# A change to a kernel

A Trainium2 kernel in Tile. Each change is traced through the code before it is run; then its result is given, and at the end why.

## The inputs

From the reference program:

~~~python
D_MODEL = 1024
BATCH = 1
SEQ = 256
DEPTH = 1
CHUNK = 64
Q_BLOCK = 128
ATT_WIDTH = D_MODEL // 2
ATT_HEAD_DIM = 64
ATT_HEADS = ATT_WIDTH // (2 * ATT_HEAD_DIM)
LRU_WIDTH = D_MODEL - ATT_WIDTH
LRU_BLOCKS = 8
LRU_BLOCK_DIM = LRU_WIDTH // LRU_BLOCKS
LRU_C = 8.0
CONV_WIDTH = 4
IN_COLS = 3 * ATT_WIDTH + 2 * LRU_WIDTH
N_EXPERTS = 32
TOP_K = 4
D_EXPERT = D_MODEL
SWIGLU_LIMIT = 7.0
SWIGLU_ALPHA = 1.702
EXPERT_BLOCK = 256
ALPHA = (2.0 * DEPTH) ** 0.25
BETA = (8.0 * DEPTH) ** -0.25
LN_EPS = 1e-5
SUBLN_EPS = 1e-5
kernel_name = "hybrid_diffattn_rglru_moe_deepnorm"
~~~

The reference program's inputs, by name, type and shape:

~~~text
x: float32 [1, 256, 1024]
ln0_g: float32 [1024]
ln0_b: float32 [1024]
w_in: float32 [1, 1024, 2560]
conv_w: float32 [1, 4, 512]
conv_b: float32 [1, 512]
w_rg_a: float32 [1, 8, 64, 64]
b_rg_a: float32 [1, 8, 64]
w_rg_x: float32 [1, 8, 64, 64]
b_rg_x: float32 [1, 8, 64]
lru_lambda: float32 [1, 512]
lam_q1: float32 [1, 64]
lam_k1: float32 [1, 64]
lam_q2: float32 [1, 64]
lam_k2: float32 [1, 64]
subln_g: float32 [1, 128]
w_out: float32 [1, 1024, 1024]
ln1_g: float32 [1, 1024]
ln1_b: float32 [1, 1024]
w_router: float32 [1, 1024, 32]
b_router: float32 [1, 32]
w_gu: float32 [1, 32, 1024, 2048]
b_gu: float32 [1, 32, 2048]
w_down: float32 [1, 32, 1024, 1024]
b_down: float32 [1, 32, 1024]
ln2_g: float32 [1, 1024]
ln2_b: float32 [1, 1024]
~~~

## The kernel

This version passes the check below. Parts that the changes do not touch are left out, as marked.

~~~python
import math
from contextlib import ExitStack
import concourse.bass as bass
import concourse.tile as tile
from concourse import mybir
from concourse._compat import with_exitstack
from concourse.masks import make_identity
F32 = mybir.dt.float32
F32R = mybir.dt.float32r
I32 = mybir.dt.int32
AF = mybir.ActivationFunctionType
OP = mybir.AluOpType
AX = mybir.AxisListType
ENG = mybir.EngineType
P = 128
D = 1024
T = 256
NT = T // P
KT = D // P
H = 4
NE = 32
CAP = 64
OCAP = 32
ALPHA = 2.0 ** 0.25
EPS = 1e-5
LAM_INIT = 0.8 - 0.6 * math.exp(-0.0)
BIG = 1e30
NW1 = 6
NW2 = 3
# ... lines 30 to 38 stand in the diff
@with_exitstack
def trunk(ctx, tc, x, ln0_g, ln0_b, w_in, conv_w, conv_b, w_rg_a, b_rg_a, w_rg_x, b_rg_x,
          lru_lambda, lam_q1, lam_k1, lam_q2, lam_k2, subln_g, w_out, ln1_g, ln1_b,
          w_router, b_router, w_gu, b_gu, w_down, b_down, ln2_g, ln2_b, out, dbg=None, nexp=NE):
    nc = tc.nc
    ctx.enter_context(tc.manual_schedule(engines={ENG.PE}))
    V, A, PE, G, SP = nc.vector, nc.scalar, nc.tensor, nc.gpsimd, nc.sync
    PSUM = bass.MemoryType.PSUM
    def show(name, ap):
        if dbg and name in dbg:
            nc.gpsimd.dma_start(dbg[name], ap)
    keep = ctx.enter_context(tc.tile_pool(name="keep", bufs=1))
    wpool = ctx.enter_context(tc.tile_pool(name="wpool", bufs=NW1))
    sb, sa, sr = ExitStack(), ExitStack(), ExitStack()
    pb = sb.enter_context(tc.tile_pool(name="pb", bufs=1, side="right"))
    pr = sr.enter_context(tc.tile_pool(name="pr", bufs=1, side="right"))
    pa = sa.enter_context(tc.tile_pool(name="pa", bufs=1))
    s1p, s2p = ExitStack(), ExitStack()
    psp = s1p.enter_context(tc.tile_pool(name="psp", bufs=4, space=PSUM, side="right"))
    pss = s2p.enter_context(tc.tile_pool(name="pss", bufs=2, space=PSUM))
    wpool2 = []
    def f32(ap):
        return ap.bitcast(F32)
    def ps1(name):
        return psp.tile([P, 512], F32, tag="ps", name=name)
    def ps2(name):
        return pss.tile([P, 2, 512], F32, tag="sc", name=name)
    acc = [keep.tile([P, D], F32, name=f"acc{t}") for t in range(NT)]
    def kunit(t, name, shape=(P, D)):
        return keep.tile(list(shape), F32, tag=f"K{t}", name=name)
    def unit(tag, name, shape=(P, 4, T), dtype=F32):
        return pa.tile(list(shape), dtype, tag=tag, name=name)
    def wtile(name, pool=0):
        return (wpool, *wpool2)[pool].tile([P, 4096], F32, tag=f"w{pool}", name=name)
    def load_in(c, parts):
        w = wtile(f"win{c}").rearrange("p (j n) -> p j n", j=KT)
        src = w_in[0][:, c * 512:(c + 1) * 512].rearrange("(j p) n -> p j n", p=P)
        n = KT // parts
        for i in range(parts):
            SP.dma_start(w[:, i * n:(i + 1) * n], src[:, i * n:(i + 1) * n])
        return w
    def load_out(c):
        w = wtile(f"wout{c}").rearrange("p (j n) -> p j n", j=4)
        SP.dma_start(w, w_out[0][c * 512:(c + 1) * 512, :].rearrange("(j p) n -> p j n", p=P))
# ... lines 83 to 94 stand in the diff
    xt = [kunit(t, f"x{t}") for t in range(NT)]
# ... lines 96 to 126 stand in the diff
    SP.dma_start(wr, w_router[0].rearrange("(j p) e -> p j e", p=P))
    br = pb.tile([1, NE], F32, name="br")
    SP.dma_start(br, b_router)
    bgu = keep.tile([P, 512], F32, name="bgu")
    for q in range(4):
        SP.dma_start(bgu[q * 32:(q + 1) * 32, :], b_gu[0][:, q * 512:(q + 1) * 512])
    g1b = pb.tile([P, D], F32, name="g1b")
    b1b = pb.tile([P, D], F32, name="b1b")
    bcast(g1b, ln1_g)
    bcast(b1b, ln1_b)
    wout[1] = load_out(1)
    nchunk = [0]
    W = {}
    def load_chunk():
        i = nchunk[0]
        nchunk[0] += 1
        e, c = divmod(i, 6)
        if e >= nexp:
            return
        r = i % (NW1 + NW2 + NW3)
        w = wtile(f"we{e}_{c}", 0 if r < NW1 else 1 if r < NW1 + NW2 else 2)
        if c < 4:
            v = w.rearrange("p (j n) -> p j n", j=2)
            s = w_gu[0, e][c * 256:(c + 1) * 256, :].rearrange("(j p) n -> p j n", p=P)
            SP.dma_start(v, s)
        else:
            v = w.rearrange("p (g j n) -> p g j n", g=2, j=2)
            s = w_down[0, e].rearrange("(g c j p) n -> p g c j n", g=2, c=2, p=P)[:, :, c - 4]
            if e == nexp - 1 and c == 5:
                for j in range(2):
                    for g in range(2):
                        SP.dma_start(v[:, g, j], s[:, g, j])
            else:
                for g in range(2):
                    SP.dma_start(v[:, g], s[:, g])
        W[e, c] = v
    for _ in range(NW1):
        load_chunk()
    ident = keep.tile([P, P], F32, name="ident")
    make_identity(nc, ident)
    warm = keep.tile([P, 1], F32, name="warm")
    eps_t = keep.tile([P, 1], F32, name="eps_t")
    V.memset(eps_t, EPS)
    zero_t = keep.tile([P, 1], F32, name="zero_t")
    V.memset(zero_t, 0.0)
# ... lines 172 to 178 stand in the diff
           allow_small_or_imprecise_dtypes=True)
    before = pb.tile([P, P], F32, name="before")
    G.memset(before, 1.0)
    G.affine_select(out=before, in_=before, pattern=[[1, P]], compare_op=OP.is_gt, fill=0.0,
                    base=0, channel_multiplier=-1)
    iota2 = keep.tile([P, 2, CAP], F32, name="iota2")
    G.iota(iota2, pattern=[[0, 2], [1, CAP]], base=0, channel_multiplier=0,
           allow_small_or_imprecise_dtypes=True)
    def ln_finish(st, name, pool):
        mv = pool.tile([P, 2], F32, tag="mv", bufs=2, name=f"mv_{name}")
        V.bn_aggr(mv, st)
        rs = pool.tile([P, 1], F32, tag="rs", bufs=2, name=f"rs_{name}")
        i = A.activation(rs, mv[:, 1:2], AF.Sqrt, bias=eps_t, scale=1.0)
        V.reciprocal(rs, rs)
        return mv, rs, i
    def split(hi, src, lo, eng=None, act=True):
        if act:
            A.activation(hi, src, AF.Copy)
        else:
            V.tensor_copy(hi, src)
        (eng or V).tensor_sub(lo, src, f32(hi))
    def small_transpose(dst, src, ps, rows):
# ... lines 201 to 207 stand in the diff
            hi, lo = [t.rearrange("p (j n) -> p j n", j=2) for t in pieces(f"{c}_{jp}")]
            split(hi, win[c][:, 2 * jp:2 * jp + 2], lo, G if jp in LOP[c] else V)
# ... lines 210 to 226 stand in the diff
        for h in range(2):
            V.bn_stats(st[:, h], xt[t][:, h * 512:(h + 1) * 512])
        mv, rs, _ = ln_finish(st, f"ln0_{t}", pa)
# ... lines 230 to 237 stand in the diff
                A.activation(tmp[:, j], pst[k2][:, j], AF.Identity, bias=gb[:, 1, k:k + 1], scale=gb[:, 0, k:k + 1])
            else:
# ... lines 240 to 246 stand in the diff
        return (hi[:, j, ms], xh[:, k]), (hi[:, j, ms], xo[:, k]), (lo[:, j, ms], xh[:, k])
    def proj(c, ps, ks, ms=(0, 1, 2, 3)):
        for k in ks:
            for m in ms:
                for i, (a, b) in enumerate(passes(c, k // 2, k % 2, k, m)):
                    PE.matmul(ps[m // 2][:, m % 2], a, b, start=k == 0 and m % 2 == 0 and i == 0,
# ... lines 253 to 339 stand in the diff
    for h in range(2):
# ... lines 341 to 361 stand in the diff
        sc = ps2(f"sc{h}")
        for qt in range(NT):
            for m in range(2):
                ms = slice(m * 64, (m + 1) * 64)
                PE.matmul(sc[:, m, qt * P:qt * 256 + P], qT[ms, h, qt * P:(qt + 1) * P],
                          kT[ms, h, :P * (qt + 1)], start=True, stop=True)
        s = pa.tile([P, 2, 384], F32, tag="s", bufs=SB, name=f"s{h}")
        sm[h] = s
        V.scalar_tensor_tensor(s, distm[:, None, :].to_broadcast([P, 2, 384]), -(2.0 ** (-8.0 * (h + 1) / H)),
                               sc[:, :, :384], op0=OP.mult, op1=OP.add)
        mx = pa.tile([P, 2, 2], F32, tag="mx", bufs=2, name=f"mx{h}")
        zs = pa.tile([P, 2, 2], F32, tag="zs", bufs=2, name=f"zs{h}")
        for qt in range(NT):
            V.tensor_reduce(mx[:, qt], s[:, :, cols[qt]], axis=AX.X, op=OP.max, negate=True)
        for qt in range(NT):
            for m in range(2):
                sm["exp"] = A.activation(s[:, m, cols[qt]], s[:, m, cols[qt]], AF.Exp, bias=mx[:, qt, m:m + 1],
                                         scale=1.0, accum_out=zs[:, qt, m:m + 1])
        V.reciprocal(zs, zs)
        V.tensor_scalar(zs[:, :, 1], zs[:, :, 1], lam, None, op0=OP.mult)
        for qt in range(NT):
# ... lines 383 to 439 stand in the diff
    cwb = pb.tile([P, 2, NE], F32, name="cwb")
    G.tensor_mul(wrg, wr, gb1[:, 0, :, None].to_broadcast([P, KT, NE]))
# ... lines 442 to 459 stand in the diff
    reco = unit("B", "reco", dtype=F32R)
    with tc.issue_after(msq.ins):
        for h in range(2):
            hs = slice(2 * h, 2 * h + 2)
            A.activation(gl[:, hs], gps[h], AF.Gelu_apprx_tanh)
            V.tensor_mul(rec[:, hs], rec[:, hs], gl[:, hs])
            split(rech[:, hs], rec[:, hs], reco[:, hs])
    show("rec", rec)
    split_out(1)
    ps = ps2("cw_ps")[:, 0]
    PE.matmul(ps[:, :2 * NE], ones, wsum, start=True, stop=False, skip_group_check=True)
    PE.matmul(ps[:, NE:2 * NE], ones[0:1, :], br, start=False, stop=True, skip_group_check=True)
    V.tensor_copy(cwb, ps[:, :2 * NE].rearrange("p (a b) -> p a b", a=2))
    mix = [[ps1(f"mix{t}_{n}") for n in range(2)] for t in range(NT)]
    def out_mm(t, n, h, o, hl, first, last):
        ts, ns = slice(t * P, (t + 1) * P), slice(n * 512, (n + 1) * 512)
        for i, (a, b) in enumerate(((h[:, ts], hl[0][:, ns]), (o[:, ts], hl[0][:, ns]), (h[:, ts], hl[1][:, ns]))):
            PE.matmul(mix[t][n], a, b, start=first and i == 0, stop=last and i == 2)
    for j in range(4):
# ... lines 479 to 508 stand in the diff
    L, m8, rem = [], [], []
    def top4(t, ps, mv, rs):
        nm, lb = small("nm", t, 1), small("lb", t, NE)
        l, m, gt, eq, cs, r = (small(n, t, w) for n, w in
                               (("L", NE), ("m8", 8), ("gt", NE), ("eq", NE), ("cs", NE), ("rem", 2)))
        L.append(l), m8.append(m), rem.append(r)
        V.tensor_scalar(nm, mv[:, 0:1], rs, -1.0, op0=OP.mult, op1=OP.mult)
        V.scalar_tensor_tensor(lb, cwb[:, 0], nm, cwb[:, 1], op0=OP.mult, op1=OP.add)
        V.scalar_tensor_tensor(l, ps, rs, lb, op0=OP.mult, op1=OP.add)
        show(f"logits{t}", l)
        V.max(m, l)
        V.tensor_scalar(gt, l, m[:, 3:4], None, op0=OP.is_gt)
        V.tensor_reduce(r[:, 0:1], gt, axis=AX.X, op=OP.add)
        V.tensor_scalar(r[:, 0:1], r[:, 0:1], -1.0, 4.0, op0=OP.mult, op1=OP.add)
        V.tensor_scalar(eq, l, m[:, 3:4], None, op0=OP.is_equal)
        V.tensor_tensor_scan(cs, ones[:, :NE], eq, 0.0, op0=OP.mult, op1=OP.add)
        V.scalar_tensor_tensor(eq, cs, r[:, 0:1], eq, op0=OP.is_le, op1=OP.mult)
        V.tensor_add(sel[:, t], gt, eq)
    def normal(t, mv, rs):
        V.tensor_scalar(n1[t], acc[t], mv[:, 0:1], rs, op0=OP.subtract, op1=OP.mult)
        G.tensor_mul(acc[t], n1[t], g1b)
        G.tensor_add(acc[t], acc[t], b1b)
        show(f"x1_{t}", acc[t])
    out_rec(0, 0)
    residual(0, 0)
    out_rec(0, 1)
    residual(0, 1)
    mv0, rs0, _ = ln_finish(st1[0], "ln1_0", pb)
    out_rec(1, 0)
# ... lines 538 to 551 stand in the diff
    normal(1, mv1, rs1)
    pos = [ps1(f"pos{t}")[:, :NE] for t in range(NT)]
    PE.matmul(pos[0], before, sel[:, 0], start=True, stop=True)
    PE.matmul(pos[1], ones, sel[:, 0], start=True, stop=False)
    PE.matmul(pos[1], before, sel[:, 1], start=False, stop=True)
    for t in range(NT):
        V.scalar_tensor_tensor(posm[:, t], pos[t], 1.0, sel[:, t], op0=OP.add, op1=OP.mult)
        V.tensor_scalar(posm[:, t], posm[:, t], -1.0, None, op0=OP.add)
    with tc.issue_after(sq1.ins):
        for t in range(NT):
            V.tensor_scalar(m8[t][:, 4:5], m8[t][:, 0:1], -1.0, None, op0=OP.mult)
            A.activation(L[t], L[t], AF.Exp, bias=m8[t][:, 4:5], scale=1.0)
            V.tensor_mul(L[t], L[t], sel[:, t])
            V.tensor_reduce(rem[t][:, 1:2], L[t], axis=AX.X, op=OP.add)
            V.reciprocal(rem[t][:, 1:2], rem[t][:, 1:2])
            V.tensor_scalar(gate[:, t], L[t], rem[t][:, 1:2], None, op0=OP.mult)
    ps = ps1("cnt_ps")
    for t in range(NT):
        PE.matmul(ps[0:1, :NE], ones[:, 0:1], sel[:, t], start=t == 0, stop=t == NT - 1)
    cnt = keep.tile([1, NE], I32, name="cnt")
    cpad = keep.tile([1, NE + 2], F32, name="cpad")
    cmax = keep.tile([1, NE + 1], I32, name="cmax")
    V.memset(cpad, 0.0)
    V.tensor_copy(cnt, ps[0:1, :NE])
    V.tensor_copy(cpad[:, 1:NE + 1], ps[0:1, :NE])
    V.tensor_tensor(cmax, cpad[:, 0:NE + 1], cpad[:, 1:NE + 2], op=OP.max)
    show("gate", gate)
    show("posm", posm)
    show("cnt", cnt)
    sa.close()
# ... lines 582 to 588 stand in the diff
    loop = ExitStack()
    wpool2.append(ctx.enter_context(tc.tile_pool(name="wpool3", bufs=NW3, reuse_waits="tile")))
# ... lines 591 to 599 stand in the diff
        n = len(es) * width
        S = wk.tile([P, NT, n], F32, tag=f"S{tag}", bufs=bufs, name=f"S{es[0]}")
        for t in range(NT):
            for i in range(len(es)):
                eng.tensor_scalar(S[:, t, i * width:(i + 1) * width], iota2[:, 0, 0:width], pm[:, t, i:i + 1],
                                  None, op0=OP.is_equal)
        xg = wk.tile([P, KT, n], F32, tag=f"xg{tag}", bufs=bufs, name=f"xg{es[0]}")
        return S, xg
    def gather_mm(S, xg, half):
        n = S.shape[-1]
        ps = mc("xg_ps")
        ks = range(half * 4, half * 4 + 4)
        for k in ks:
            for t in range(NT):
                PE.matmul(ps[:, (k % 4) * n:(k % 4 + 1) * n], n1[t][:, k * P:(k + 1) * P], S[:, t],
                          start=t == 0, stop=t == NT - 1)
        for k in ks:
            o, s = xg[:, k], ps[:, (k % 4) * n:(k % 4 + 1) * n]
            g, b = gb1[:, 0, k:k + 1], gb1[:, 1, k:k + 1]
            if half:
                V.tensor_scalar(o, s, g, b, op0=OP.mult, op1=OP.add)
            else:
                A.activation(o, s, AF.Identity, bias=b, scale=g)
# ... lines 623 to 653 stand in the diff
        ps = mc(f"actT_ps{e}")
        for c in range(2):
            PE.transpose(ps[:, c * P:(c + 1) * P], g[:, (2 * b + c) * P:(2 * b + c + 1) * P], ident)
        A.activation(at, ps[:, :2 * P].rearrange("p (c n) -> p c n", c=2), AF.Copy)
    def gtile(e):
        return wk.tile([P, 512], F32, tag="g", name=f"g{e}")
    def down_mm(e, at, w, tag, bufs):
        ng = P // w
        n = D // ng
        nb = KT // ng
        ps = pdn.tile([P, 512], F32, tag="dn", name=f"y{e}")
        for c in range(nb):
            for q in range(ng):
                k = q * nb + c
                for g in range(ng):
                    PE.matmul(ps[g * w:(g + 1) * w, :n], at[:, c, q * w:(q + 1) * w],
                              W[e, 4 + k % 4 // 2][:, k // 4, k % 2, g * n:(g + 1) * n],
                              start=c == 0 and q == 0, stop=c == nb - 1 and q == ng - 1, skip_group_check=True)
        y = wk.tile([P, n], F32, tag="y" + tag, bufs=bufs, name=f"ysb{e}")
        A.activation(y, ps[:, :n], AF.Copy)
        return y
    def gate_t(e, w, pm, eng, tag, bufs):
        sg = wk.tile([P, NT, P], F32, tag="sgate" + tag, bufs=bufs, name=f"sgate{e}")
        for t in range(NT):
            if w == CAP:
                eng.tensor_scalar(sg[:, t], iota2.rearrange("p a b -> p (a b)"), pm[:, t, 0:1],
                                  gate[:, t, e:e + 1], op0=OP.is_equal, op1=OP.mult)
            else:
                for g in range(P // w):
                    eng.tensor_scalar(sg[:, t, g * w:(g + 1) * w], iota2[:, 0, 0:w], pm[:, t, 0:1],
                                      gate[:, t, e:e + 1], op0=OP.is_equal, op1=OP.mult)
        ps = mc(f"gt_ps{e}")
        for t in range(NT):
            PE.transpose(ps[:, t * P:(t + 1) * P], sg[:, t], ident)
        gt = wk.tile([P, T], F32, tag="gtT" + tag, bufs=bufs, name=f"gtT{e}")
        A.activation(gt, ps[:, :T], AF.Copy)
        return gt
    def combine(e, w, y, gt):
        n = y.shape[-1]
        for t in range(NT):
            for g0 in range(0, P // w, 2):
                pp = [mc(f"cb{e}_{t}_{g0 + g}") for g in range(2)]
                for g in range(2):
                    gs = slice((g0 + g) * w, (g0 + g + 1) * w)
                    PE.matmul(pp[g][:, :n], gt[gs, t * P:(t + 1) * P], y[gs, :], start=True, stop=True)
                for g in range(2):
                    ns = slice((g0 + g) * n, (g0 + g + 1) * n)
                    V.tensor_add(acc[t][:, ns], acc[t][:, ns], pp[g][:, :n])
    def shifted(e, i):
        pm = wk.tile([P, NT, 1], F32, tag="pm", name=f"pm{e}_{i}")
        V.tensor_scalar(pm, posm[:, :, e:e + 1], -float(CAP + i * OCAP), None, op0=OP.add)
        return pm
    def more_up(e, i, aof):
        S, xg = gather([e], OCAP, shifted(e, i), V, "o", 1)
        for half in range(2):
            gather_mm(S, xg, half)
        g = gtile(e)
        swiglu(e, gu_mm(e, xg, 0, OCAP), 0, g)
# ... lines 712 to 715 left out
    def levels(cv, f, e, aof):
        with tc.If(cv > CAP, preferred_fallthrough_block=False):
# ... lines 718 to 741 left out
    def start_acc():
# ... lines 743 to 745 left out
        for t in range(NT):
# ... lines 747 to 749 left out
            for n in range(2):
                ns = slice(n * 512, (n + 1) * 512)
# ... lines 752 to 761 left out
        ps = gu_mm(e, xgs[gi][1], gj * CAP, CAP)
# ... lines 763 to 775 left out
        at = wk.tile([P, 4, P], F32, tag="actT", name=f"actT{e}")
# ... lines 777 to 783 left out
    fin = ctx.enter_context(tc.tile_pool(name="fin", bufs=1, side="right", reuse_waits="tile"))
# ... lines 785 to 788 left out
    of = out.rearrange("b (t p) d -> p (b t) d", p=P)
    for t in range(NT):
# ... lines 791 to 793 left out
        mv, rs, _ = ln_finish(st, f"ln2_{t}", fin)
        for n in range(2):
            ns = slice(n * 512, (n + 1) * 512)
# ... lines 797 to 804 left out
def kernel(**inputs):
# ... lines 806 to 812 left out
    for name in _INS:
        a = _np.ascontiguousarray(inputs[name])
        arrays[f"in_{name}_dram"] = a
        args.append(nc.dram_tensor(f"in_{name}_dram", a.shape, _mybir.dt.from_np(a.dtype), kind="ExternalInput").ap())
    for i, (shape, dtype) in enumerate(_OUTS):
        dt = _mybir.dt.from_np(_np.dtype(dtype))
        args.append(nc.dram_tensor(f"out_{i}_dram", shape, dt, kind="ExternalOutput").ap())
# ... lines 820 to 823 left out
~~~

## The check

Each version is built for the chip and then run in the instruction-level simulator with its race detector on. The run must end, and the outputs must be finite and agree with the reference within bounds. A version can fail by a data race, a semaphore race, a deadlock, NaN or inf, wrong values, a read of memory that it has not written, or a refusal by the build. The simulator fills memory that was never written with NaN and refuses most reads of bytes that still belong to an earlier tile. Tile gives a tile its slot at its first write; tiles of one tag take their slots in the order in which the code first writes them, while other ready work may be reordered; a deadlock over slots is found when the kernel is built.

## Change 1, to the kernel above

~~~diff
--- before.py
+++ after.py
@@ -30,9 +30,9 @@
 NW3 = 1
 EARLY = 3
 NOF = (T - CAP) // OCAP
-WARM = 8
-SB = 3
-LOP = ((1, 3), (1, 3), (1, 3), (0, 3), (1, 3), (1, 3), (1, 3))
+WARM = (8, 6, 3, 8)
+SB = 4
+LOP = ((0, 2, 3), (1, 3), (1, 3), (0, 1, 3), (0, 1, 2, 3), (0, 2), (1,))
 RING = 1024
 TKW = dict(schedule_with_timeline_sim=True)
 GROUPS = [[e, e + 1] for e in range(0, NE, 2)]
@@ -83,12 +83,16 @@
         return w
     def bcast(tile, row):
         SP.dma_start(tile, row.to_broadcast([P, D]))
-    rows_d = pa.tile([16, P], F32, name="rows_d")
+    tmps = [pa.tile([P, 2, T], F32, tag="s", bufs=SB, name=f"xn{k2}") for k2 in range(SB)]
+    distm = pa.tile([P, 384], F32, name="distm")
+    lamt = unit("U4", "lamt", (1, 6, 64))
+    lamr, lam2 = lamt[:, 0:4], lamt[:, 4:6]
+    wg = unit("W", "wg", (P, 2, 4, P))
+    xo = unit("xo", "xo", (P, KT, T), F32R)
+    rows_d = pa.tile([16, P], F32, tag="rows", name="rows_d")
     rows_c = pa.tile([32, P], F32, name="rows_c")
-    rows_1 = pa.tile([16, P], F32, name="rows_1")
+    rows_1 = pa.tile([16, P], F32, tag="rows", name="rows_1")
     row_s = pa.tile([1, P], F32, name="row_s")
-    lamt = unit("U2", "lamt", (1, 6, 64))
-    lamr, lam2 = lamt[:, 0:4], lamt[:, 4:6]
     for i, r in enumerate((ln0_g, ln0_b)):
         SP.dma_start(rows_d[8 * i:8 * i + 8, :], r.rearrange("(k c) -> k c", c=P))
     xf = x.rearrange("b (t p) d -> p (b t) d", p=P)
@@ -96,31 +100,30 @@
     for t in range(NT):
         SP.dma_start(xt[t], xf[:, t])
     win, wout = {}, {}
-    win[3] = load_in(3, 4)
+    win[0] = load_in(0, 4)
+    win[1] = load_in(1, 2)
+    for i, l in enumerate((lam_q1, lam_k1, lam_q2, lam_k2)):
+        SP.dma_start(lamr[:, i, :], l)
+    win[3] = load_in(3, 2)
     SP.dma_start(rows_c[0:16, :], conv_w[0].rearrange("w (b c) -> (w b) c", c=P))
     SP.dma_start(rows_c[16:20, :], conv_b.rearrange("o (b c) -> (o b) c", c=P))
     SP.dma_start(rows_c[20:24, :], b_rg_a[0].rearrange("(b two) d -> b (two d)", two=2))
     SP.dma_start(rows_c[24:28, :], b_rg_x[0].rearrange("(b two) d -> b (two d)", two=2))
     SP.dma_start(rows_c[28:32, :], lru_lambda.rearrange("o (b c) -> (o b) c", c=P))
-    win[0] = load_in(0, 2)
-    wg = unit("W", "wg", (P, 2, 4, P))
     G.memset(wg, 0.0)
     for i, w in enumerate((w_rg_a, w_rg_x)):
         s = w[0].rearrange("(b two) c d -> two c b d", two=2)
         for g in range(2):
             SP.dma_start(wg[g * 64:(g + 1) * 64, i, :, g * 64:(g + 1) * 64], s[g])
+    for i, r in enumerate((ln1_g, ln1_b)):
+        SP.dma_start(rows_1[8 * i:8 * i + 8, :], r[0].rearrange("(k c) -> k c", c=P))
+    SP.dma_start(row_s, subln_g)
+    win[2] = load_in(2, 2)
     lnb = []
     for r, n, tag in ((ln0_g, "g0b", "A"), (ln0_b, "b0b", "B")):
         b = unit(tag, n, (P, D))
         bcast(b, r[None, :])
         lnb.append(b)
-    win[1] = load_in(1, 2)
-    for i, l in enumerate((lam_q1, lam_k1, lam_q2, lam_k2)):
-        SP.dma_start(lamr[:, i, :], l)
-    for i, r in enumerate((ln1_g, ln1_b)):
-        SP.dma_start(rows_1[8 * i:8 * i + 8, :], r[0].rearrange("(k c) -> k c", c=P))
-    SP.dma_start(row_s, subln_g)
-    win[2] = load_in(2, 2)
     win[4] = load_in(4, 2)
     wout[0] = load_out(0)
     wr = pb.tile([P, KT, NE], F32, name="wr")
@@ -172,7 +175,6 @@
     A.activation(warm, eps_t, AF.Sqrt)
     ones = keep.tile([P, P], F32, name="ones")
     G.memset(ones, 1.0)
-    distm = pa.tile([P, 384], F32, name="distm")
     G.iota(distm[:, 0:128], pattern=[[-1, 128]], base=0, channel_multiplier=1,
            allow_small_or_imprecise_dtypes=True)
     G.iota(distm[:, 128:384], pattern=[[-1, 256]], base=128, channel_multiplier=1,
@@ -201,7 +203,7 @@
         PE.matmul(ps[:, :rows], src, ident[:rows, :rows], start=True, stop=True)
         V.tensor_copy(dst, ps[:, :rows])
     def pieces(name):
-        return [pr.tile([P, 1024], F32R, tag=tag, bufs=4, name=f"{tag}{name}") for tag in ("hi", "lo")]
+        return [pr.tile([P, 1024], F32R, tag=tag, bufs=n, name=f"{tag}{name}") for tag, n in (("hi", 4), ("lo", 3))]
     halves = {}
     def split_in(c):
         for jp in range(4):
@@ -210,17 +212,24 @@
             halves[c, jp] = hi, lo
     def split_out(c):
         for j in range(4):
-            hi, lo = pieces(f"o{c}_{j}")
+            if (c, j) == (1, 3):
+                hi = pr.tile([P, 1024], F32R, tag="hi", bufs=4, name="hio1_3")
+                lo = keep.tile([P, D], F32R, tag="K1", name="loo1_3")
+            else:
+                hi, lo = pieces(f"o{c}_{j}")
             split(hi, wout[c][:, j], lo, G if j in LOP[5 + c] else V)
             halves[5 + c, j] = hi, lo
-    for i in range(WARM):
-        PE.matmul(ps2(f"warm{i}")[:, 0, :P], ident, ident, start=True, stop=True)
+    wps = [ps2(f"warm{i}")[:, 0] for i in range(2)]
+    def busy(n):
+        for i in range(n):
+            PE.matmul(wps[0][:, :P], ident, ident, start=True, stop=True)
+    busy(WARM[0])
     gb = pa.tile([P, 2, KT], F32, name="gb")
-    small_transpose(gb.rearrange("p r k -> p (r k)"), rows_d, ps2("gb_ps")[:, 0], 16)
+    small_transpose(gb.rearrange("p r k -> p (r k)"), rows_d, wps[1], 16)
+    busy(WARM[1])
     hold = pr.tile([P, 1024], F32R, tag="hi", bufs=4, name="hold")
     V.memset(f32(hold[:, 0:1]), 0.0)
     xh = pr.tile([P, KT, T], F32R, tag="xh", name="xh")
-    xo = unit("xo", "xo", (P, KT, T), F32R)
     pst = [psp.tile([P, 2, T], F32, tag="ps", name=f"xT{k2}") for k2 in range(4)]
     for t in range(NT):
         st = pa.tile([P, 2, 6], F32, tag="st", bufs=2, name=f"st0_{t}")
@@ -230,8 +239,9 @@
         V.tensor_scalar(xt[t], xt[t], mv[:, 0:1], rs, op0=OP.subtract, op1=OP.mult)
         for k in range(KT):
             PE.transpose(pst[k // 2][:, k % 2, t * P:(t + 1) * P], xt[t][:, k * P:(k + 1) * P], ident)
+        busy(WARM[2 + t])
     for k2 in range(4):
-        tmp = pa.tile([P, 2, T], F32, tag="s", bufs=SB, name=f"xn{k2}")
+        tmp = tmps[k2] if k2 < SB else pa.tile([P, 2, T], F32, tag="s", bufs=SB, name=f"xn{k2}")
         for j in range(2):
             k = 2 * k2 + j
             if k2 % 2 == 0:
@@ -240,7 +250,7 @@
                 V.tensor_scalar(tmp[:, j], pst[k2][:, j], gb[:, 0, k:k + 1], gb[:, 1, k:k + 1],
                                 op0=OP.mult, op1=OP.add)
         sl = slice(2 * k2, 2 * k2 + 2)
-        split(xh[:, sl], tmp, xo[:, sl], G if k2 == 3 else V, act=k2 % 2 == 1)
+        split(xh[:, sl], tmp, xo[:, sl], act=k2 % 2 == 0)
     def passes(c, jp, j, k, m):
         hi, lo = halves[c, jp]
         ms = slice(m * P, (m + 1) * P)
@@ -253,87 +263,17 @@
                               stop=k == KT - 1 and i == 2, skip_group_check=True)
     def pj(c):
         return [psp.tile([P, 2, T], F32, tag="ps", name=f"pj{c}_{h}") for h in range(2)]
-    split_in(3)
-    xl = unit("U1", "xl", (P, 4, T + 3))
-    V.memset(xl[:, :, 0:3], 0.0)
-    ps = pj(3)
-    proj(3, ps, range(KT))
-    for h in range(2):
-        A.activation(xl[:, 2 * h:2 * h + 2, 3:], ps[h], AF.Copy)
-    pc = pa.tile([P, 8, 4], F32, name="pc")
-    small_transpose(pc.rearrange("p r b -> p (r b)"), rows_c, ps2("pc_ps")[:, 0], 32)
     split_in(0)
-    for t in range(NT):
-        G.tensor_mul(acc[t], xt[t], lnb[0])
-        G.tensor_add(acc[t], acc[t], lnb[1])
-        show(f"xn{t}", acc[t])
-    xc = unit("U4", "xc")
-    for b in range(4):
-        V.tensor_scalar(xc[:, b], xl[:, b, 3:3 + T], pc[:, 3, b:b + 1], pc[:, 4, b:b + 1], op0=OP.mult, op1=OP.add)
-        for w in range(3):
-            V.scalar_tensor_tensor(xc[:, b], xl[:, b, w:w + T], pc[:, w, b:b + 1], xc[:, b],
-                                   op0=OP.mult, op1=OP.add)
-    show("xc", xc)
     qT = unit("U3", "qT")
     ps = pj(0)
     proj(0, ps, range(KT))
     for h in range(2):
         A.activation(qT[:, 2 * h:2 * h + 2], ps[h], AF.Copy, scale=0.125)
-    r_t = unit("A", "r_t")
-    i_t = unit("B", "i_t")
-    for which, dst, bi in ((0, r_t, 5), (1, i_t, 6)):
-        for h in range(2):
-            ps = psp.tile([P, 2, T], F32, tag="ps", name=f"gate{which}_{h}")
-            for m in range(2):
-                PE.matmul(ps[:, m], wg[:, which, 2 * h + m], xc[:, 2 * h + m], start=True, stop=True)
-            for m in range(2):
-                b = 2 * h + m
-                sig = A.activation(dst[:, b], ps[:, m], AF.Sigmoid, bias=pc[:, bi, b:b + 1])
-    csp = pa.tile([P, 4], F32, name="csp")
-    e1 = pa.tile([P, 4], F32, name="e1")
-    s1 = pa.tile([P, 4], F32, name="s1")
-    z1 = pa.tile([P, 4], F32, name="z1")
-    h1 = pa.tile([P, 4], F32, name="h1")
-    ncsp = pa.tile([P, 4], F32, name="ncsp")
-    lams = pa.tile([1, 2], F32, name="lams")
-    lam1 = pa.tile([1, 1], F32, name="lam1")
-    lam = pa.tile([P, 1], F32, name="lam")
-    V.scalar_tensor_tensor(e1, pc[:, 7], -1.0, pc[:, 7], op0=OP.mult, op1=OP.max)
-    V.tensor_mul(lam2, lamr[:, 0::2, :], lamr[:, 1::2, :])
-    V.tensor_reduce(lams, lam2, axis=AX.X, op=OP.add)
-    with tc.issue_after(sig.ins):
-        A.activation(e1, e1, AF.Exp, scale=-1.0)
-        A.activation(lams, lams, AF.Exp)
-    G.tensor_scalar(s1, e1, 2.0, None, op0=OP.add)
-    V.reciprocal(s1, s1)
-    G.tensor_mul(s1, s1, e1)
-    G.tensor_mul(z1, s1, s1)
-    G.memset(h1, 1.0 / 17)
-    for n in (15, 13, 11, 9, 7, 5, 3, 1):
-        G.tensor_mul(h1, h1, z1)
-        G.tensor_scalar(h1, h1, 1.0 / n, None, op0=OP.add)
-    G.tensor_mul(h1, h1, s1)
-    G.tensor_scalar(h1, h1, 2.0, None, op0=OP.mult)
-    G.tensor_scalar(csp, pc[:, 7], -1.0, 0.0, op0=OP.mult, op1=OP.max)
-    G.tensor_add(csp, csp, h1)
-    G.tensor_scalar(ncsp, csp, 8.0, None, op0=OP.mult)
-    G.tensor_scalar(csp, csp, -8.0, None, op0=OP.mult)
-    V.tensor_sub(lam1, lams[:, 0:1], lams[:, 1:2])
-    V.tensor_scalar(lam1, lam1, LAM_INIT, None, op0=OP.add)
-    V.scalar_tensor_tensor(distm, distm, -1.0, distm, op0=OP.mult, op1=OP.max)
-    G.memset(distm[0:64, 64:128], BIG)
-    G.memset(distm[0:64, 320:384], BIG)
-    th = kunit(0, "th", (P, 4, T))
-    a2 = kunit(1, "a2", (P, 4, T))
-    V.tensor_mul(i_t, i_t, xc)
-    with tc.issue_after(sig.ins):
-        for b in range(4):
-            A.activation(th[:, b], r_t[:, b], AF.Tanh, scale=ncsp[:, b:b + 1])
-        for b in range(4):
-            A.activation(r_t[:, b], r_t[:, b], AF.Exp, scale=csp[:, b:b + 1])
-    V.tensor_mul(a2, r_t, r_t)
-    V.scalar_tensor_tensor(th, a2, 1.0, th, op0=OP.add, op1=OP.mult)
     split_in(1)
+    for t in range(NT):
+        G.tensor_mul(acc[t], xt[t], lnb[0])
+        G.tensor_add(acc[t], acc[t], lnb[1])
+        show(f"xn{t}", acc[t])
     kT = unit("U1", "kT")
     ps = pj(1)
     proj(1, ps, range(KT))
@@ -341,21 +281,20 @@
         A.activation(kT[:, 2 * h:2 * h + 2], ps[h], AF.Copy)
     show("qT", qT)
     show("kT", kT)
+    lams = pa.tile([1, 2], F32, name="lams")
+    lam1 = pa.tile([1, 1], F32, name="lam1")
+    lam = pa.tile([P, 1], F32, name="lam")
+    V.tensor_mul(lam2, lamr[:, 0::2, :], lamr[:, 1::2, :])
+    V.tensor_reduce(lams, lam2, axis=AX.X, op=OP.add)
+    A.activation(lams, lams, AF.Exp)
+    V.tensor_sub(lam1, lams[:, 0:1], lams[:, 1:2])
+    V.tensor_scalar(lam1, lam1, LAM_INIT, None, op0=OP.add)
     ps = ps2("ps_lam")[:, 0]
     PE.matmul(ps[:, 0:1], ones[0:1, :], lam1, start=True, stop=True)
     V.tensor_copy(lam, ps[:, 0:1])
-    split_in(2)
-    v_sb = unit("U2", "v_sb", (P, NT, 512))
-    vps = [ps1(f"v{t}") for t in range(NT)]
-    def values(ks):
-        for k in ks:
-            hi, lo = halves[2, k // 2]
-            for t in range(NT):
-                ts = slice(t * P, (t + 1) * P)
-                for i, (a, b) in enumerate(((xh[:, k, ts], hi[:, k % 2]), (xo[:, k, ts], hi[:, k % 2]),
-                                            (xh[:, k, ts], lo[:, k % 2]))):
-                    PE.matmul(vps[t], a, b, start=k == 0 and i == 0, stop=k == KT - 1 and i == 2)
-    aT = unit("W", "aT", (P, H, 384))
+    V.scalar_tensor_tensor(distm, distm, -1.0, distm, op0=OP.mult, op1=OP.max)
+    G.memset(distm[0:64, 64:128], BIG)
+    G.memset(distm[0:64, 320:384], BIG)
     sm = {}
     cols = (slice(0, 128), slice(128, 384))
     def scores(h):
@@ -383,57 +322,134 @@
             V.tensor_scalar(s[:, 1, cols[qt]], s[:, 1, cols[qt]], zs[:, qt, 1:2], None, op0=OP.mult)
             V.scalar_tensor_tensor(s[:, 0, cols[qt]], s[:, 0, cols[qt]], zs[:, qt, 0:1], s[:, 1, cols[qt]],
                                    op0=OP.mult, op1=OP.subtract)
+    split_in(3)
+    xl = unit("U2", "xl", (P, 4, T + 3))
+    V.memset(xl[:, :, 0:3], 0.0)
+    xps = pj(3)
+    proj(3, xps, range(0, 1))
+    scores(0)
+    scores(1)
+    proj(3, xps, range(1, 3))
+    pc = pa.tile([P, 8, 4], F32, name="pc")
+    small_transpose(pc.rearrange("p r b -> p (r b)"), rows_c, ps1("pc_ps"), 32)
+    scores(2)
+    proj(3, xps, range(3, 5))
+    scores(3)
+    proj(3, xps, range(5, 8))
+    for h in range(2):
+        A.activation(xl[:, 2 * h:2 * h + 2, 3:], xps[h], AF.Copy)
+    split_in(2)
+    xc = unit("U4", "xc")
+    for b in range(4):
+        V.tensor_scalar(xc[:, b], xl[:, b, 3:3 + T], pc[:, 3, b:b + 1], pc[:, 4, b:b + 1], op0=OP.mult, op1=OP.add)
+        for w in range(3):
+            V.scalar_tensor_tensor(xc[:, b], xl[:, b, w:w + T], pc[:, w, b:b + 1], xc[:, b],
+                                   op0=OP.mult, op1=OP.add)
+    show("xc", xc)
+    csp = pa.tile([P, 4], F32, name="csp")
+    e1 = pa.tile([P, 4], F32, name="e1")
+    s1 = pa.tile([P, 4], F32, name="s1")
+    z1 = pa.tile([P, 4], F32, name="z1")
+    h1 = pa.tile([P, 4], F32, name="h1")
+    ncsp = pa.tile([P, 4], F32, name="ncsp")
+    V.scalar_tensor_tensor(e1, pc[:, 7], -1.0, pc[:, 7], op0=OP.mult, op1=OP.max)
+    A.activation(e1, e1, AF.Exp, scale=-1.0)
+    G.tensor_scalar(s1, e1, 2.0, None, op0=OP.add)
+    V.reciprocal(s1, s1)
+    G.tensor_mul(s1, s1, e1)
+    G.tensor_mul(z1, s1, s1)
+    G.memset(h1, 1.0 / 17)
+    for n in (15, 13, 11, 9, 7, 5, 3, 1):
+        G.tensor_mul(h1, h1, z1)
+        G.tensor_scalar(h1, h1, 1.0 / n, None, op0=OP.add)
+    G.tensor_mul(h1, h1, s1)
+    G.tensor_scalar(h1, h1, 2.0, None, op0=OP.mult)
+    G.tensor_scalar(csp, pc[:, 7], -1.0, 0.0, op0=OP.mult, op1=OP.max)
+    G.tensor_add(csp, csp, h1)
+    G.tensor_scalar(ncsp, csp, 8.0, None, op0=OP.mult)
+    G.tensor_scalar(csp, csp, -8.0, None, op0=OP.mult)
+    v_sb = unit("U2", "v_sb", (P, NT, 512))
+    vps = [ps1(f"v{t}") for t in range(NT)]
+    def values(ks):
+        for k in ks:
+            hi, lo = halves[2, k // 2]
+            for t in range(NT):
+                ts = slice(t * P, (t + 1) * P)
+                for i, (a, b) in enumerate(((xh[:, k, ts], hi[:, k % 2]), (xo[:, k, ts], hi[:, k % 2]),
+                                            (xh[:, k, ts], lo[:, k % 2]))):
+                    PE.matmul(vps[t], a, b, start=k == 0 and i == 0, stop=k == KT - 1 and i == 2)
+    aT = {}
     def weights_t(h):
+        if not aT:
+            aT[0] = unit("W", "aT", (P, H, 384))
         ps = ps1(f"aT{h}")
         for i in range(3):
             PE.transpose(ps[:, i * P:(i + 1) * P], sm[h][:, 0, i * P:(i + 1) * P], ident)
-        A.activation(aT[:, h], ps[:, :384], AF.Copy)
-    values((0, 1))
-    scores(0)
-    scores(1)
-    values((2, 3))
-    scores(2)
-    scores(3)
-    values((4, 5, 6, 7))
+        A.activation(aT[0][:, h], ps[:, :384], AF.Copy)
+    r_t = unit("A", "r_t")
+    i_t = unit("B", "i_t")
+    values((0, 1, 2))
+    for which, dst, bi in ((0, r_t, 5), (1, i_t, 6)):
+        for h in range(2):
+            ps = psp.tile([P, 2, T], F32, tag="ps", name=f"gate{which}_{h}")
+            for m in range(2):
+                PE.matmul(ps[:, m], wg[:, which, 2 * h + m], xc[:, 2 * h + m], start=True, stop=True)
+            for m in range(2):
+                b = 2 * h + m
+                with tc.issue_after(sm["exp"].ins):
+                    sig = A.activation(dst[:, b], ps[:, m], AF.Sigmoid, bias=pc[:, bi, b:b + 1])
+    values((3,))
+    weights_t(0)
+    weights_t(1)
+    values((4, 5))
+    weights_t(2)
+    weights_t(3)
+    values((6, 7))
     for t in range(NT):
         A.activation(v_sb[:, t], vps[t], AF.Copy)
-    with tc.issue_after(sm["exp"].ins):
+    split_in(4)
+    th = kunit(0, "th", (P, 4, T))
+    a2 = kunit(1, "a2", (P, 4, T))
+    V.tensor_mul(i_t, i_t, xc)
+    with tc.issue_after(sig.ins):
+        for b in range(4):
+            A.activation(th[:, b], r_t[:, b], AF.Tanh, scale=ncsp[:, b:b + 1])
+        for b in range(4):
+            aexp = A.activation(r_t[:, b], r_t[:, b], AF.Exp, scale=csp[:, b:b + 1])
+    V.tensor_mul(a2, r_t, r_t)
+    V.scalar_tensor_tensor(th, a2, 1.0, th, op0=OP.add, op1=OP.mult)
+    with tc.issue_after(aexp.ins):
         A.activation(th, th, AF.Sqrt)
     V.tensor_mul(th, th, i_t)
     rec = unit("U4", "rec")
     for b in range(4):
         V.tensor_tensor_scan(rec[:, b], r_t[:, b], th[:, b], 0.0, op0=OP.mult, op1=OP.add)
-    split_in(4)
     gps = pj(4)
     proj(4, gps, range(0, 2))
-    weights_t(0)
-    weights_t(1)
-    proj(4, gps, range(2, 3))
-    weights_t(2)
-    weights_t(3)
     gsub = pa.tile([P, 1], F32, name="gsub")
     gb1 = keep.tile([P, 2, KT], F32, name="gb1")
     ps = ps1("gb1_ps")
     small_transpose(gsub, row_s, ps, 1)
     V.tensor_scalar(gsub, gsub, 1.0 - LAM_INIT, None, op0=OP.mult)
-    small_transpose(gb1.rearrange("p r k -> p (r k)"), rows_1, ps, 16)
-    proj(4, gps, range(3, 4))
-    op = pss.tile([P, NT, H, P], F32, tag="sc", name="op")
+    small_transpose(gb1.rearrange("p r k -> p (r k)"), rows_1, ps1("gb1_ps"), 16)
     on = kunit(0, "on", (P, NT, H, P))
     ms = pa.tile([P, NT, H], F32, name="ms")
+    op = [ps2(f"op{qt}")[:, 0].rearrange("p (h c) -> p h c", h=H) for qt in range(NT)]
     for qt in range(NT):
         for h in range(H):
             for kt in range(qt + 1):
-                PE.matmul(op[:, qt, h], aT[:, h, (qt + kt) * P:(qt + kt + 1) * P], v_sb[:, kt, h * P:(h + 1) * P],
+                PE.matmul(op[qt][:, h], aT[0][:, h, (qt + kt) * P:(qt + kt + 1) * P], v_sb[:, kt, h * P:(h + 1) * P],
                           start=kt == 0, stop=kt == qt, skip_group_check=True)
-        for h in range(H):
-            A.activation(on[:, qt, h], op[:, qt, h], AF.Square, accum_out=ms[:, qt, h:h + 1])
-    msq = A.activation(ms, ms, AF.Sqrt, bias=eps_t, scale=1.0 / 128)
+    with tc.issue_after(aexp.ins):
+        for qt in range(NT):
+            for h in range(H):
+                A.activation(on[:, qt, h], op[qt][:, h], AF.Square, accum_out=ms[:, qt, h:h + 1])
+        msq = A.activation(ms, ms, AF.Sqrt, bias=eps_t, scale=1.0 / 128)
     V.reciprocal(ms, ms)
     for qt in range(NT):
         for h in range(H):
-            V.tensor_scalar(on[:, qt, h], op[:, qt, h], ms[:, qt, h:h + 1], None, op0=OP.mult)
-    proj(4, gps, range(4, 6))
+            V.tensor_scalar(on[:, qt, h], op[qt][:, h], ms[:, qt, h:h + 1], None, op0=OP.mult)
+    proj(4, gps, range(2, 6))
     wrg = pb.tile([P, KT, NE], F32, name="wrg")
     wrb = pb.tile([P, KT, NE], F32, name="wrb")
     wsum = pb.tile([P, 2, NE], F32, name="wsum")
@@ -442,18 +458,18 @@
     G.tensor_mul(wrb, wr, gb1[:, 1, :, None].to_broadcast([P, KT, NE]))
     V.tensor_reduce(wsum[:, 0], wrg.rearrange("p k e -> p e k"), axis=AX.X, op=OP.add)
     V.tensor_reduce(wsum[:, 1], wrb.rearrange("p k e -> p e k"), axis=AX.X, op=OP.add)
-    split_out(0)
-    proj(4, gps, range(6, 8), (0, 1))
-    atp = pss.tile([P, H, T], F32, tag="sc", name="atp")
     atth = unit("U1", "atth", dtype=F32R)
     atto = unit("U3", "atto", dtype=F32R)
     for hh in range(2):
-        for h in (2 * hh, 2 * hh + 1):
+        atp = ps2(f"atp{hh}")[:, 0].rearrange("p (h t) -> p h t", h=2)
+        for h in range(2):
             for qt in range(NT):
-                PE.transpose(atp[:, h, qt * P:(qt + 1) * P], on[:, qt, h], ident)
+                PE.transpose(atp[:, h, qt * P:(qt + 1) * P], on[:, qt, 2 * hh + h], ident)
         hs = slice(2 * hh, 2 * hh + 2)
-        A.activation(atth[:, hs], atp[:, hs], AF.Identity, bias=zero_t, scale=gsub)
-        V.scalar_tensor_tensor(atto[:, hs], atp[:, hs], gsub, f32(atth[:, hs]), op0=OP.mult, op1=OP.subtract)
+        A.activation(atth[:, hs], atp, AF.Identity, bias=zero_t, scale=gsub)
+        V.scalar_tensor_tensor(atto[:, hs], atp, gsub, f32(atth[:, hs]), op0=OP.mult, op1=OP.subtract)
+    split_out(0)
+    proj(4, gps, range(6, 8), (0, 1))
     proj(4, gps, range(6, 8), (2, 3))
     gl = kunit(1, "gl", (P, 4, T))
     rech = unit("A", "rech", dtype=F32R)
@@ -479,30 +495,42 @@
         for t in range(NT):
             for n in range(2):
                 out_mm(t, n, atth[:, j], atto[:, j], halves[5, j], j == 0, False)
-    def out_rec(t, n):
-        for j in range(4):
+    def out_rec(t, n, js=range(4)):
+        for j in js:
             out_mm(t, n, rech[:, j], reco[:, j], halves[6, j], False, j == 3)
+    pgu, begun = [], {}
+    def open_pgu():
+        pgu.append(ctx.enter_context(tc.tile_pool(name="pgu", bufs=4, space=PSUM, reuse_waits="tile")))
+    def begin_gu(e, w=CAP):
+        n = 2 * D * w // P
+        ps = [pgu[0].tile([P, 512], F32, tag="gu", name=f"h{e}_{b}") if w == CAP else
+              pdn.tile([P, 512], F32, tag="dn", name=f"h{e}") for b in range(n // 512)]
+        for b in range(n // 512):
+            for g in range(P // w):
+                q = (g * n + b * 512) // 512
+                PE.matmul(ps[b][g * w:(g + 1) * w], ident[:, 32 * q + e:32 * q + e + 1].to_broadcast([P, w]), bgu,
+                          start=True, stop=False, skip_group_check=True)
+        if w == CAP:
+            begun[e] = ps
+        return ps
     n1 = [kunit(t, f"n1_{t}") for t in range(NT)]
     rT = pr.tile([P, KT, T], F32, tag="xh", name="rT")
     sel = pb.tile([P, NT, NE], F32, name="sel")
     gate = keep.tile([P, NT, NE], F32, name="gate")
     posm = keep.tile([P, NT, NE], F32, name="posm")
     st1 = [pb.tile([P, 2, 6], F32, tag="st", bufs=2, name=f"st1_{t}") for t in range(NT)]
-    rps = {}
     def residual(t, n):
         ns = slice(n * 512, (n + 1) * 512)
         V.scalar_tensor_tensor(acc[t][:, ns], acc[t][:, ns], ALPHA, mix[t][n], op0=OP.mult, op1=OP.add)
         V.bn_stats(st1[t][:, n], acc[t][:, ns])
     def rows_t(t, n):
-        if t not in rps:
-            rps[t] = ps2(f"rT{t}")
+        ps = ps2(f"rT{t}_{n}")[:, 0] if t == 0 else ps1(f"rT{t}_{n}")
         for j in range(4):
             k = n * 4 + j
-            PE.transpose(rps[t][:, n, j * P:(j + 1) * P], acc[t][:, k * P:(k + 1) * P], ident)
-        A.activation(rT[:, n * 4:n * 4 + 4, t * P:(t + 1) * P],
-                     rps[t][:, n].rearrange("p (j n) -> p j n", j=4), AF.Copy)
-    def logits(t, ps):
-        for k in range(KT):
+            PE.transpose(ps[:, j * P:(j + 1) * P], acc[t][:, k * P:(k + 1) * P], ident)
+        A.activation(rT[:, n * 4:n * 4 + 4, t * P:(t + 1) * P], ps.rearrange("p (j n) -> p j n", j=4), AF.Copy)
+    def logits(t, ps, ks=range(KT)):
+        for k in ks:
             PE.matmul(ps, rT[:, k, t * P:(t + 1) * P], wrg[:, k], start=k == 0, stop=k == KT - 1)
     def small(tag, t, n):
         return pb.tile([P, n], F32, tag=tag, bufs=2, name=f"{tag}{t}")
@@ -538,14 +566,21 @@
     residual(1, 0)
     rows_t(0, 0)
     rows_t(0, 1)
-    out_rec(1, 1)
+    out_rec(1, 1, range(2))
+    lg = [ps1("lg0")[:, :NE]]
+    logits(0, lg[0])
+    out_rec(1, 1, range(2, 4))
     residual(1, 1)
     mv1, rs1, sq1 = ln_finish(st1[1], "ln1_1", pb)
-    lg = [ps1(f"lg{t}")[:, :NE] for t in range(NT)]
-    logits(0, lg[0])
     rows_t(1, 0)
+    s2p.close()
+    open_pgu()
+    begin_gu(0)
     rows_t(1, 1)
-    logits(1, lg[1])
+    lg.append(ps1("lg1")[:, :NE])
+    logits(1, lg[1], range(4))
+    logits(1, lg[1], range(4, 8))
+    begin_gu(1)
     top4(0, lg[0], mv0, rs0)
     top4(1, lg[1], mv1, rs1)
     normal(0, mv0, rs0)
@@ -582,7 +617,6 @@
     wpool2.append(ctx.enter_context(tc.tile_pool(name="wpool2", bufs=NW2, reuse_waits="tile")))
     for _ in range(NW2):
         load_chunk()
-    s2p.close()
     s1p.close()
     sr.close()
     sb.close()
@@ -591,9 +625,8 @@
     for _ in range(NW3):
         load_chunk()
     wk = loop.enter_context(tc.tile_pool(name="wk", bufs=2, side="right", reuse_waits="tile"))
-    pgu = loop.enter_context(tc.tile_pool(name="pgu", bufs=2, space=PSUM, reuse_waits="tile"))
-    pdn = loop.enter_context(tc.tile_pool(name="pdn", bufs=1, space=PSUM, reuse_waits="tile"))
-    pmc = loop.enter_context(tc.tile_pool(name="pmc", bufs=3, space=PSUM, reuse_waits="tile"))
+    pdn = loop.enter_context(tc.tile_pool(name="pdn", bufs=1, space=PSUM, reuse_waits="tile", side="right"))
+    pmc = loop.enter_context(tc.tile_pool(name="pmc", bufs=3, space=PSUM, reuse_waits="tile", side="right"))
     def mc(name):
         return pmc.tile([P, 512], F32, tag="mc", name=name)
     def gather(es, width, pm, eng, tag, bufs):
@@ -623,31 +656,25 @@
     def gu_mm(e, xg, o, w):
         ng = P // w
         n = 2 * D // ng
-        ps = (pgu.tile([P, n], F32, tag="gu", name=f"h{e}") if w == CAP else
-              pdn.tile([P, n], F32, tag="dn", name=f"h{e}"))
-        for b in range(n // 512):
-            for g in range(ng):
-                q = (g * n + b * 512) // 512
-                PE.matmul(ps[g * w:(g + 1) * w, b * 512:(b + 1) * 512],
-                          ident[:, 32 * q + e:32 * q + e + 1].to_broadcast([P, w]), bgu,
-                          start=True, stop=False, skip_group_check=True)
+        ps = begun.pop(e) if e in begun and w == CAP else begin_gu(e, w)
+        begun.pop(e, None)
         nb = n // 512
         order = [(k, b) for k in range(KT - 2) for b in range(nb)]
         order += [(k, b) for b in range(nb) for k in range(KT - 2, KT)]
         for k, b in order:
             for g in range(ng):
                 c0 = g * n + b * 512
-                PE.matmul(ps[g * w:(g + 1) * w, b * 512:(b + 1) * 512], xg[:, k, o:o + w],
+                PE.matmul(ps[b][g * w:(g + 1) * w], xg[:, k, o:o + w],
                           W[e, k // 2][:, k % 2, c0:c0 + 512],
                           start=False, stop=k == KT - 1, skip_group_check=True)
-        return ps[:, :n]
+        return ps
     def swiglu(e, ps, b, g):
         ns = slice(b * 256, (b + 1) * 256)
         l = wk.tile([P, 256], F32, tag="l", name=f"l{e}")
         s = wk.tile([P, 256], F32, tag="sg", name=f"sg{e}")
-        V.tensor_scalar(g[:, ns], ps[:, b * 512:(b + 1) * 512:2], 7.0, None, op0=OP.min)
+        V.tensor_scalar(g[:, ns], ps[b][:, 0::2], 7.0, None, op0=OP.min)
         A.activation(s, g[:, ns], AF.Sigmoid, scale=1.702)
-        V.tensor_scalar(l, ps[:, b * 512 + 1:(b + 1) * 512:2], 7.0, -7.0, op0=OP.min, op1=OP.max)
+        V.tensor_scalar(l, ps[b][:, 1::2], 7.0, -7.0, op0=OP.min, op1=OP.max)
         V.scalar_tensor_tensor(l, l, 1.0, g[:, ns], op0=OP.add, op1=OP.mult)
         V.tensor_mul(g[:, ns], l, s)
     def act_t(e, g, b, at):
~~~

### Trace

1. Hunks in order.
 - Constants: `WARM` becomes a tuple, `SB` goes 3 to 4, and `LOP` has new G/V assignments, still 7 entries.
 - Inputs: `tmps`, `distm`, `wg`, `xo` are declared early; `lamt` moves from U2 to U4; `rows_d` and `rows_1` share tag `rows`. The load order becomes win0, 1, 3, 2, 4.
 - `pieces`: `lo` goes from 4 buffers to 3. `split_out(1)` at j=3 puts its lo in K1.
 - Warm-up goes into `wps`, with `busy(n)`.
 - Body reorder: q, k, lam, proj 3 mixed with scores, conv, values mixed with gates and `weights_t`, recurrence, `op` and `atp` split into two tiles each.
 - Tail: `rows_t` on single tiles, `s2p` closed early, `pgu` with 4 one-bank tiles, `begin_gu` for experts 0 and 1, `pdn` and `pmc` on the right side.

2. Does tag `rows` (one slot) stall SP for ever? `rows_1`'s DMA waits for the release of `rows_d`, whose last reader is the `gb` `small_transpose` on PE. Before it PE has only `busy(8)`, which needs `ident`. `rows_d` comes from the first DMAs, and `ident` is built on chip. Nothing there needs a DMA behind `rows_1`. No cycle.

3. Tag `s`, 4 slots. First writes are xn0..xn3, then s0..s3. Every `tmps[k2]` ends its life at its `split`. s0..s3 stay until `weights_t(h)`, four tiles in four slots. `k2 < SB` always holds, so no fifth tile appears.

4. Shared `pa` tags, by first write.
 - U4: lamt, xc, rec. lamt's last read is the reduce into `lams`, before xc. xc's last reads are the gate matmuls and `V.tensor_mul(i_t, i_t, xc)`, before the scans write rec.
 - U2: xl, v_sb. xl ends with the conv, and the v copies come later.
 - U1: kT, atth. U3: qT, atto. Both first occupants end with the scores.
 - W: wg, aT. aT is created inside the first `weights_t`; on PE that follows `values((3,))`, hence follows all gate matmuls reading wg.
 - A: g0b, r_t, rech. B: b0b, i_t, reco. g0b and b0b end with the acc operations on G.

5. `lo` with three slots. Projection 0: lo0_3 needs lo0_0 free, which happens after k=0,1 of `proj(0,...)`. Those need only hi0_0, lo0_0, xh and xo. Projection 3 is the tight one: `proj(3, xps, range(0, 1))` uses k=0, then scores 0 and 1 come before k=1. Could those scores wait on something behind lo3_3? LOP[3]=(0,1,3) puts lo3_3 on G, and the distm memsets are on G too. sc0 and sc1 need two `sc` slots: ps_lam holds one until the V copy to lam, and the other is free. Their matmuls do not read distm. So PE reaches k=1 and lo3_0 goes free without them. Only sc2 needs sc0 evacuated, and that lies after k=1,2.

6. Output splits. The lo order is lo4_0..3, loo0_0..3, loo1_0..2. loo0_3 needs loo0_0's `out_mm` for j=0, which needs all four mix slots. Those need gps evacuated by Gelu; Gelu is after msq, which depends on op, aT and v_sb, is queued after aexp, and needs th out of K0 for `on`. Then `out_rec(0, 0)` reads j=0..3 of group 6 together: four hi slots, three lo slots and K1. K1's order is x1, a2, gl, loo1_3, n1_1. gl is freed by the multiply into rec; n1_1 is written by `normal(1)`, after `out_rec(1,1)` has read loo1_3. loo1_3 is F32R, is written by `tensor_sub` over 1024 columns, and is read under `halves[6, 3]`. The names match.

7. PSUM `ps`, four banks. xT0-3, then pj0 and pj1 pairs, pj3 pair plus pc_ps, then v0, v1 held while gates and aT0..3 pass through the other two. Sigmoids are queued on ACT after the last exp of `scores(3)`, whose matmuls are already issued on PE. Then the pj4 pair plus two `gb1_ps` makes four. Mix takes all four. After `residual(0,*)` two are free: lg0 takes one, rT1_0 another; mix10's goes to rT1_1; lg1 gets mix11's or rT1_0's. lg0 stays until `top4(0)`. pos and cnt follow on freed banks. No request outruns supply.

8. PSUM `sc`, two slots: warm0, warm1, ps_lam, sc0..sc3, op0, op1, atp0, atp1, cw_ps, rT0_0, rT0_1. op0 and op1 are freed by the V scaling into `on`, before the atp transposes that read `on`. `[:, 0]` gives 512 columns: 4×128 for op, 2×256 for atp. Shapes agree with `atth[:, hs]`.

9. Accumulation flags. `proj` starts at k=0, even m, i=0; that clears the bank's bits, and the odd m then overwrites. The Trainium skill's PSUM page states this per bank and quadrant. The split k ranges interleave only with other banks. In op, each h group finishes before the next h starts in the same bank. `logits(1)` in two halves starts at k=0 and stops at k=7. `out_rec(1, 1)` in halves stays in mix[1][1], with lg0 in its own bank.

10. `s2p.close()` then `pgu`. pss held the left four banks. Could pgu overlap psp? psp is `side="right"`, four banks, so pgu's 4×1 fits on the left. Readers of rT0_0 and rT0_1 are ACT copies; the first pgu write goes through Tile's release tracking. After `s1p.close()`, pdn 1 and pmc 3 fill the right four: 8 in total.

11. `begin_gu(0)`: n=2·1024·64/128=1024, two tiles. b=0: q=0,2; b=1: q=1,3; columns 32q+e of ident select bgu rows 32q+e, as loaded by the four bgu DMAs. Experts 0 and 1 use four slots. The two starts in one bank touch partitions 0-63 and 64-127, different quadrants. `gu_mm` adds `c0 = g*n + b*512` to `ps[b][g*w:...]`, matching q. With w=32, n=512 and one pdn tile, and `pdn` is defined by then. `begun.pop(e, None)` after a w=32 call could at worst cause a fresh bias start, still correct. `swiglu` reads `ps[b][:, 0::2]` and `1::2`, 256 each.

12. Weight loads. wpool has six slots: win0,1,3,2,4, wout0; wout1 waits on win0's split, and chunks 0-5 wait on later ones. The SP DMAs needed on the way to those splits (wr, br and rows among them) all stand earlier. No cycle.

13. Space: pa gains one 3072-byte `s` slot and loses 512 by the shared rows; pr loses 4096. The net is down.

14. csp chain, pc: pc is written from `pc_ps` before conv and `e1`; `lams` before `lam1`; `aexp` is bound before its `issue_after`. ACT edges run sm["exp"], sig, aexp, msq, Gelu, each with its inputs independent of later ones.

15. Weighing: the riskiest new access is the read of loo1_3 in K1, closed by gl's release before it and `normal(1)` after `out_rec(1, 1)`. Next is pgu over pss's banks, closed by the right-side psp and the tracked releases. Lines 763 to 775 are unseen and decide how the gu list is consumed. No fault was found, so the forecast is a pass.

Verdict before the run: it passes the check (chance of passing: 82 in 100).

### Result

The version passed the check.

## Why change 1 passed

A near version deadlocked:

~~~text
DeadlockException: Deadlock detected!
Tile we0_5_164 (needed by I-165, InstDMACopy from kernel.py::164) is waiting for a slot of tag 'w0' of pool 'wpool' (bufs=6); all of that tag's slots are held by we0_0_153, we0_1_155, we0_2_157, we0_3_159, we0_4_161, wout1_151.
Tile loo1_3_1137 (needed by I-1139, InstTensorTensor from kernel.py::201) is waiting for a slot of tag 'lo' of pool 'pr' (bufs=3); all of that tag's slots are held by loo1_0_1125, loo1_1_1129, loo1_2_1133.
If the tiles on a line above must be live at the same time, raise bufs= for their tag or give some of them another tag.
  line 843, in kernel: with _tile.TileContext(nc, **TKW) as tc:
~~~

From that version to this one:

~~~diff
--- before.py
+++ after.py
@@ -213,5 +213,9 @@
     def split_out(c):
         for j in range(4):
-            hi, lo = pieces(f"o{c}_{j}")
+            if (c, j) == (1, 3):
+                hi = pr.tile([P, 1024], F32R, tag="hi", bufs=4, name="hio1_3")
+                lo = keep.tile([P, D], F32R, tag="K1", name="loo1_3")
+            else:
+                hi, lo = pieces(f"o{c}_{j}")
             split(hi, wout[c][:, j], lo, G if j in LOP[5 + c] else V)
             halves[5 + c, j] = hi, lo
~~~

The tight place is `split_out(1)` now that "lo" has 3 buffers. `out_rec(0, 0)` reads `halves[6, j][1]` for j = 0 to 3. `out_rec(0, 1)`, `out_rec(1, 0)` and both parts of `out_rec(1, 1)` then read the pieces again. All four lo pieces must therefore be live together.

In the near version the fourth came from `pieces`. The message shows `loo1_3` waiting while `loo1_0`, `loo1_1` and `loo1_2` hold every "lo" slot. By the code, `loo1_0` is last read in `out_rec(1, 1, range(2))`. PE, under `manual_schedule`, reaches that only after j=3 of `out_rec(0, 0)`, which needs `loo1_3`. The message does not print that PE edge; the code gives it. The first line follows: `wout1` keeps its w0 slot because its j=3 split cannot finish, so `we0_5` waits.

Here `lo = keep.tile([P, D], F32R, tag="K1", name="loo1_3")` takes that piece out of "lo". K1 is free by then: `gl` is last read by the multiply into `rec`, which needs nothing from `split_out(1)`. The next owner, `n1_1`, is first written in `normal(1, mv1, rs1)`, after the last matmul on `loo1_3`. "hi" keeps 4 buffers for its four pieces.

The deciding rule, from the code and the message: tiles that must be live together need a slot each.

On a chip. No chip run of this version is shown, and a pass in the simulator leaves that open.

The trace in hindsight. The forecast was right. Step 6 decided it: it counted "four hi slots, three lo slots and K1" for `out_rec(0, 0)` and followed K1 through x1, a2, gl, loo1_3, n1_1. The recount agrees. The near run confirms that three lo slots alone do not suffice. The pass settles, for the simulator, step 12's claim of no cycle over w0 and step 10's reuse of the pss banks by `pgu`. Step 15 named lines 763 to 775 as unseen; how they use the list from `gu_mm` was left open, and the pass answers it only by result.

To carry over. When a tag loses a buffer, count the tiles that one consumer reads together and reads again later in a fixed engine order. If one is moved to another tag, check that tag's previous and next owner as well.
